# A change to a kernel

A Trainium2 kernel in raw Bass. Each change is traced through the code before it is run; then its result is given, and at the end why.

## The inputs

From the reference program:

~~~python
D_MODEL = 1024
BATCH = 1
SEQ = 256
DEPTH = 1
MEM_LEN = 256
EPS = 1e-6
DA_HEADS = 4
DA_QK_DIM = 64
DA_V_DIM = 2 * DA_QK_DIM
DA_WIDTH = DA_HEADS * DA_V_DIM
QK_WIDTH = DA_HEADS * 2 * DA_QK_DIM
POOL_WINDOWS = (2, 4, 8, 16)
POOL_GROUPS = len(POOL_WINDOWS)
POOL_WIDTH = D_MODEL - DA_WIDTH
POOL_GROUP_DIM = POOL_WIDTH // POOL_GROUPS
MIX_WIDTH = DA_WIDTH + POOL_WIDTH
IN_WIDTH = 2 * QK_WIDTH + DA_WIDTH + POOL_WIDTH
ROPE_THETA = 500000.0
ROPE_DIM = DA_QK_DIM // 4
BLOCK_Q = 128
X_HEADS = 4
X_HEAD_DIM = D_MODEL // X_HEADS
D_FF = -(-(8 * D_MODEL) // (3 * 256)) * 256
DEPTH_2 = 2
RET_HEADS = 4
RET_DK = 128
RET_DV = 128
RET_CHUNK = 128
ROPE_BASE = 10000.0
NSA_HEADS = 8
NSA_KV_GROUPS = 2
NSA_HPG = NSA_HEADS // NSA_KV_GROUPS
NSA_HD = 64
CMP_BLOCK = 32
CMP_STRIDE = 16
SLC_BLOCK = 64
N_SELECT = 8
FORCED_LOCAL = 2
FORCE_BONUS = 1.0e4
WINDOW = 512
Q_BLOCK = 128
HGRN_HEADS = 8
HGRN_DK = D_MODEL // HGRN_HEADS
HGRN_DV = D_MODEL // HGRN_HEADS
HGRN_CHUNK = 64
def setup_inputs(seed=0):
    out = dict(first_inputs(seed))
    for name, value in second_inputs(seed + 1).items():
        if name != "x":
            out[name + "_2"] = value
    return out
def setup_inputs(seed=0):
    import zlib
    import numpy as np
    out = dict(_drawn_inputs(seed))
    spreads = {}
    factors = {'lambda_k1': 2.851,
     'lambda_q2': 3.004,
     'g_subln': 4.361,
     'g_mix_post': 3.166,
     'g_x_pre': 3.662,
     'g_x_post': 11.748,
     'g_ffn_pre': 9.649,
     'g_ffn_post': 20.283,
     'cmp_pos_k_2': 33.501,
     'cmp_w1_k_2': 3.064,
     'cmp_w2_k_2': 2.983,
     'cmp_pos_v_2': 18.45,
     'hgrn_norm_g_2': 67.453,
     'norm_mix_g_2': 2.974,
     'norm_ffn_g_2': 7.033}
    for name, (base, spread) in spreads.items():
        noise = np.random.default_rng([zlib.crc32(name.encode()), seed]).standard_normal(out[name].shape)
        drawn = base * np.exp(spread * noise) if base else spread * noise
        out[name] = __import__('jax').numpy.asarray(drawn.astype(out[name].dtype))
    for name, factor in factors.items():
        out[name] = (out[name] * factor).astype(out[name].dtype)
    return out
~~~

## The kernel

This version passes the check below. Parts that the changes do not touch are left out, as marked.

~~~python
import math
from contextlib import ExitStack
import numpy as np
import concourse.bass as bass
from concourse import mybir
ALU = mybir.AluOpType
ACT = mybir.ActivationFunctionType
AX = mybir.AxisListType.X
F32 = mybir.dt.float32
F32R = mybir.dt.float32r
I32 = mybir.dt.int32
P = 128
D = 1024
S = 256
NT = S // P
# ... lines 16 to 22 left out
RING = 4
SLOT = UNIT + 4
HEADS_NSA = 8
LAM_INIT = 0.8 - 0.6 * math.exp(-0.3 * 0)
NCMP = S // 16 - 1
# ... lines 28 to 57 left out
for _name in POWS:
    POW_COL[_name] = slice(_at, _at + POW_N.get(_name, 1))
# ... lines 60 to 63 left out
for _name, _n in [("ident", 128), ("half", 8), ("zeros", 128), ("causal", 128), ("cmpmask", NT * NCMP),
                  ("cmpvalid", NT), ("rot64", 128), ("rot128", 128), ("invfreq", 1)]:
# ... lines 66 to 79 left out
    at = 0
# ... lines 81 to 86 left out
def build(nc, stream, x_in, mem_in, pos_in, gains_in, rows_in, consts_in, poolm_in, wpool_in, retm_in,
# ... lines 88 to 90 left out
    def sem(name):
        if name not in sems:
            sems[name] = ctx.enter_context(nc.semaphore(name))
        return sems[name]
    def sb(stack, name, shape, dt=F32):
        return stack.enter_context(nc.sbuf_tensor("s_" + name, shape, dt))
    with ctx:
# ... lines 98 to 104 left out
        cst = sb(ctx, "cst", [P, N_CONST])
        gains = sb(ctx, "gains", [P, N_GAIN])
        gb = sb(ctx, "gb", [P, D])
        ms = sb(ctx, "ms", [P, N_POW])
        rstd = sb(ctx, "rstd", [P, N_POW])
        cmax = sb(ctx, "cmax", [P, 16])
# ... lines 111 to 116 stand in the diff
        def gain(name, k=0):
            a, _ = GAIN[name]
            return gains[:, a + k:a + k + 1]
        ident = const("ident")
        mask_full = cst[:, CONST["zeros"][0]:CONST["zeros"][0] + 256]
        a_ = ExitStack()
# ... lines 123 to 155 left out
        rv = sb(b_, "rv", [P, NT, 512])
        rg = sb(b_, "rg", [P, NT, 512])
        nqT = sb(b_, "nqT", [P, 4, S])
        kc2 = y[:].rearrange("p t n -> p (t n)")[:, 1024:2048].rearrange("p (k g n) -> p k g n", k=2, g=2)
        ksT = sb(b_, "ksT", [P, 2, 2, S])
        vsw = sb(b_, "vsw", [P, NT, 256])
# ... lines 162 to 165 left out
        vcm = sb(b_, "vcm", [16, 2, 64])
        pc = sb(b_, "pc", [P, HEADS_NSA * NT, NCMP])
        braw = sb(b_, "braw", [P, 2, 512])
        rcos = sb(b_, "rcos", [P, S])
        rsin = sb(b_, "rsin", [P, S])
        retd = sb(b_, "retd", [P, 4, 384])
        on = sb(b_, "on", [P, NT * 4, P])
        rp = sb(b_, "rp", [P, 2, 384])
        b2 = ExitStack()
        w1 = sb(b2, "w1", [P, 2, 16, 64])
        blk = y[:].rearrange("p t n -> p (t n)")[:, 0:4 * NCMP * 16].rearrange("p (k g n j) -> p k g n j", k=2,
# ... lines 177 to 183 stand in the diff
        gT = npT[0:NG_COLS, 0, 0, 0:S]
        pcT = y[0:16, :, :].rearrange("p t (k n) -> p (t k) n", n=P)
        b4.close()
        osq = braw[:].rearrange("p a (b n) -> p (a b) n", n=P)
        b_.close()
        c_ = ExitStack()
# ... lines 190 to 196 left out
        at = sb(c_, "at", [P, 8, 3, P])
# ... lines 198 to 200 left out
        DB = [ctx.enter_context(nc.psum_tensor(f"D{i}", [P, 512], F32)) for i in range(4)]
        TB = [ctx.enter_context(nc.psum_tensor(f"T{i}", [P, 512], F32)) for i in range(2)]
# ... lines 203 to 206 left out
        NORMS = [("g_mix_pre", "x0", None), ("g_mem", "mem", None), ("g_x_pre", "x1", 1),
# ... lines 208 to 222 left out
        banks = {f"{k}{i}": b[i] for k, b in (("G", G), ("D", DB), ("T", TB)) for i in range(len(b))}
        def sum_banks(ph):
            return [banks[k] for k in SUMS[ph]]
        def norm_banks(n):
            if n == 2:
                return [DB[2], DB[3], TB[0], TB[1]]
            ph = {3: "xo", 4: "dn0", 5: "eo", 6: "dn1", 7: "oo"}.get(n)
            return DB if ph is None else [b for k, b in banks.items() if k not in SUMS[ph]]
        def late_kv_bank(j):
            return {5: TB[0], 6: DB[0], 7: DB[1]}[j]
        def wait_sum(eng, ph, c):
            if c < 3:
# ... lines 235 to 240 stand in the diff
        @block.sync
        def _(sp):
            for t in range(NT):
                sp.dma_start(xn[:, t, :], x_in[t * P:(t + 1) * P, :]).then_inc(sem(f"x_in{t}"), 16)
            sp.dma_start(cst[:, 0:CONST_FIRST], consts_in[:, 0:CONST_FIRST]).then_inc(sem("cst_first_in"), 16)
# ... lines 246 to 263 left out
        def _(pool):
# ... lines 265 to 267 left out
            def power(name):
                c, n = POW_COL[name], POW_N.get(name, 1)
                pool.wait_ge(ms_ready, pow_at(name) + 1)
                nc.gpsimd.tensor_tensor(rstd[:, c], ms[:, c], const("half")[:, 0:n],
# ... lines 272 to 321 left out
        def _(act):
            def split(u, i=None):
                if u >= N_UNITS:
                    return
                k = 0 if i is None else i
                act.wait_ge(landed[u % RING], k * 16 + 16 * (u // RING + 1))
                if u >= RING:
                    act.wait_ge(unit_done, k * RING + (u - RING + 1))
                n = KT * NG_COLS if u == NG_UNIT else UNIT
                nc.scalar.activation(whi[:, u % RING, 0:n], raw[:, u % RING, 0:n], ACT.Copy)\
                    .then_inc(hi_ready, 1)
            def norm_squares(n, src, scratch, version=None, parts=range(4)):
                for c in parts:
# ... lines 335 to 338 left out
                    nc.scalar.activation(scratch(c), chunk(src, c), ACT.Square, scale=D ** -0.5,
                                         accum_out=ss[:, 16 + c:17 + c]).then_inc(sem("norm_sq"), 1)
            def norm_hi(n, dst):
                for kt in range(KT):
                    if kt % 2 == 0:
                        act.wait_ge(sem("norm_tr"), 4 * n + kt // 2 + 1)
                    nc.scalar.activation(dst[:, kt, :], halves(norm_banks(n)[kt // 2][:])[:, kt % 2, :], ACT.Copy,
                                         scale=gain(NORMS[n][0], kt)).then_inc(sem("norm_hi"), 1)
# ... lines 347 to 351 left out
            def evac(u, dst, func=ACT.Copy, scale=1.0):
                act.wait_ge(unit_done, u + 1)
                nc.scalar.activation(dst, halves(G[bank(u)][:]), func, scale=scale)\
                    .then_inc(bank_read[bank(u)], 1)
            def rope_raw(j, u, buf, which):
                act.wait_ge(unit_done, u + 1)
                if j >= 2:
                    act.wait_ge(sem("rope_done" + which), j - 1)
                nc.scalar.activation(buf[:, j % 2, :], G[bank(u)][:], ACT.Copy)\
                    .then_inc(sem("rope_raw" + which), 1)
            def post_squares(k0, ph, n):
                for c in range(4):
# ... lines 364 to 366 left out
                    nc.scalar.activation(chunk(y, c), sum_banks(ph)[c][:], ACT.Square, scale=D ** -0.5,
                                         accum_out=ss[:, 24 + c:25 + c]).then_inc(sem("post_sq"), 1)
# ... lines 369 to 371 left out
            def mlp(f):
                u0, p0 = BASE[f"gu{f}"], f * (GU // 2)
                def pair(q, i=None):
# ... lines 375 to 383 left out
                    nc.scalar.activation(dst, halves(hb[:, q % 2, :]), ACT.Copy).then_inc(sem("h_hi"), 1)
# ... lines 385 to 419 left out
            for gp in range(2):
                act.wait_ge(sem("pooled"), gp + 1)
                nc.scalar.activation(sm[:, gp, :, :], halves(DB[gp][:]), ACT.Copy).then_inc(sem("pooled_out"), 1)
            rope_raw(3, u0 + 7, qraw, "_a")
            for g in range(4):
                if g % 2 == 0:
                    act.wait_ge(sem("pool_mix"), g // 2 + 1)
                nc.scalar.activation(xTh[:, 4 + g, :], halves(DB[2 + g // 2][:])[:, g % 2, :], ACT.Copy,
                                     scale=gain("pool_scale", g)).then_inc(sem("pool_hi"), 1)
            split(u0 + 7 + RING)
            act.wait_ge(sem("lam_dots"), 1)
            nc.scalar.activation(small[:, 2:4], small[:, 0:2], ACT.Exp).then_inc(sem("lam_exp"), 1)
            def exps(s):
                kend = P * (s % 2 + 1)
                act.wait_ge(sem("da_max"), s + 1)
                for m in range(2):
                    ins = nc.scalar.activation(sm[:, s % 2, m, 0:kend], sm[:, s % 2, m, 0:kend], ACT.Exp,
                                               bias=small[:, 8 + 2 * (s % 2) + m:9 + 2 * (s % 2) + m],
                                               scale=0.125,
                                               accum_out=small[:, 12 + 2 * (s % 2) + m:13 + 2 * (s % 2) + m])
# ... lines 440 to 454 left out
            for h in range(4):
                kv_evac(h + 1)
                for s in (2 * h, 2 * h + 1):
# ... lines 458 to 461 left out
                    nc.scalar.activation(aT[:, s % 2, 0:n], TB[s % 2][:, 0:n], ACT.Copy).then_inc(sem("aT"), 1)
# ... lines 463 to 472 left out
            for hp in range(2):
                act.wait_ge(sem("da_T"), hp + 1)
                nc.scalar.activation(xTh[:, 2 * hp:2 * hp + 2, :], halves(DB[hp][:]), ACT.Copy,
                                     scale=small[:, 20:21]).then_inc(sem("da_hi"), 1)
# ... lines 477 to 487 left out
            def x_exp(h):
                act.wait_ge(sem("x_max"), h + 1)
                for t in range(NT):
                    ins = nc.scalar.activation(px[:, h % 2, t, :], halves(DB[h % 2][:])[:, t, :], ACT.Exp,
                                               bias=small[:, 24 + 2 * (h % 2) + t:25 + 2 * (h % 2) + t],
                                               scale=0.0625,
                                               accum_out=small[:, 28 + 2 * (h % 2) + t:29 + 2 * (h % 2) + t])
                ins.then_inc(sem("x_exp"), 1)
            def x_T(h):
# ... lines 497 to 499 left out
                nc.scalar.activation(pxT[:, h % 2, :, :], halves(TB[h % 2][:]), ACT.Copy)\
                    .then_inc(sem("x_pT"), 1)
            def x_hi(h):
                act.wait_ge(sem("x_out"), h + 1)
                nc.scalar.activation(xTh[:, 2 * h:2 * h + 2, :], halves(DB[2 + h % 2][:]), ACT.Copy)\
                    .then_inc(sem("x_hi"), 1)
            evac(u0, xqT[:, 0:2, :])
            split(u0 + RING)
            evac(u0 + 1, xqT[:, 2:4, :])
            split(u0 + 1 + RING)
            x_exp(0)
            evac(u0 + 2, xqT[:, 4:6, :])
# ... lines 512 to 514 left out
            evac(u0 + 3, xqT[:, 6:8, :])
# ... lines 516 to 532 left out
            for j in range(2):
                evac(u0 + j, nqT[:, 2 * j:2 * j + 2, :])
                split(u0 + j + RING)
            act.wait_ge(unit_done, u0 + 3)
            for half in range(2):
                for g in range(2):
                    ins = nc.scalar.activation(kc2[64 * half:64 * half + 64, :, g, :],
                                               halves(G[bank(u0 + 2)][64 * g:64 * g + 64, :]), ACT.Copy)
# ... lines 541 to 543 left out
            for half in range(2):
                for g in range(2):
                    ins = nc.scalar.activation(ksT[64 * half:64 * half + 64, :, g, :],
                                               halves(G[bank(u0 + 3)][64 * g:64 * g + 64, :]), ACT.Copy)
            ins.then_inc(bank_read[bank(u0 + 3)], 1)
            split(u0 + 3 + RING)
            evac(u0 + 4, vsw[:])
            split(u0 + 4 + RING)
            act.wait_ge(sem("cmp_hid"), 1)
            for kind in range(2):
                ins = nc.scalar.activation(hid[0:64, kind, :, 0:NCMP],
                                           TB[kind][0:64, 0:2 * NCMP].rearrange("p (g n) -> p g n", g=2),
                                           ACT.Gelu_apprx_tanh)
            ins.then_inc(sem("cmp_gelu"), 1)
            act.wait_ge(unit_done, u0 + 6)
            nc.scalar.activation(gT, G[bank(u0 + 5)][0:NG_COLS, 0:S], ACT.Sigmoid)\
                .then_inc(bank_read[bank(u0 + 5)], 1)
            split(u0 + 5 + RING)
# ... lines 562 to 613 stand in the diff
            nc.scalar.activation(osq, on[:], ACT.Square).then_inc(sem("gn_sq"), 1)
            split(u0 + 13 + RING)
            split(BASE["eo"] + RING)
            for hp in range(2):
                act.wait_ge(sem("ret_T"), hp + 1)
                nc.scalar.activation(xTh[:, 2 * hp:2 * hp + 2, :], halves(DB[hp][:]), ACT.Copy)\
# ... lines 620 to 625 left out
            for j in range(4):
                evac(u0 + j, qd[:, 2 * j:2 * j + 2, :], ACT.Silu)
                split(u0 + j + RING)
            for j in range(4):
# ... lines 630 to 633 left out
                evac(u, kd[:, 2 * j:2 * j + 2, :], ACT.Sigmoid, scale=-1.0)
                split(u + RING)
            for j in range(4):
                evac(u0 + 8 + j, vh[:, :, 256 * j:256 * j + 256], ACT.Copy, scale=DK_HG ** -0.5)
                split(u0 + 8 + j + RING)
            for j in range(4):
                evac(u0 + 12 + j, gh[:, :, 256 * j:256 * j + 256], ACT.Sigmoid)
# ... lines 641 to 647 left out
            def hg_hi(b):
                act.wait_ge(sem("hg_T"), b + 1)
                nc.scalar.activation(xTh[:, 2 * b:2 * b + 2, :], halves(DB[b][:]), ACT.Copy,
                                     scale=gain("hgrn")).then_inc(sem("hg_hi"), 1)
# ... lines 652 to 661 left out
        def _(dve):
            chain = [0]
            def link(ins):
                chain[0] += 1
                ins.then_inc(sem("dve_chain"), 1)
                dve.wait_ge(sem("dve_chain"), chain[0])
            def split(u, i=None):
                if u >= N_UNITS:
                    return
                k = 0 if i is None else i
                dve.wait_ge(hi_ready, k * RING + (u + 1))
                n = KT * NG_COLS if u == NG_UNIT else UNIT
                nc.vector.tensor_tensor(wlo[:, u % RING, 0:n], raw[:, u % RING, 0:n],
                                        whi[:, u % RING, 0:n], ALU.subtract).then_inc(lo_ready, 1)
# ... lines 676 to 678 left out
            def tile_mean(name, t, at_):
                nc.vector.scalar_tensor_tensor(ms[:, POW_COL[f"{name}.{t}"]], ss[:, at_ + 2 * t:at_ + 2 * t + 1],
                                               EPS, ss[:, at_ + 2 * t + 1:at_ + 2 * t + 2], ALU.add, ALU.add)\
# ... lines 682 to 685 left out
            def norm_diag(name, t):
                k = POW_COL[f"{name}.{t}"]
                dve.wait_ge(rstd_ready, pow_at(f"{name}.{t}") + 1)
                nc.vector.tensor_scalar(diag[:, t, :], ident, rstd[:, k], None, ALU.mult)\
# ... lines 690 to 704 left out
            def rope_turn(j, dst, buf, which):
                dve.wait_ge(sem("rope_rot" + which), j + 1)
                sin = sinT if which == "_a" else rsin
                link(nc.vector.tensor_tensor(halves(buf[:, j % 2, :]), halves((TB if which == "_a" else G)[j % 2][:]),
                                             same_rows(sin[:], 2), ALU.mult))
                nc.vector.tensor_tensor(dst, dst, halves(buf[:, j % 2, :]), ALU.add)\
                    .then_inc(sem("rope_done" + which), 1)
            def rope_cos(j, u, dst, which):
                dve.wait_ge(sem("rope_raw" + which), j + 1)
                cos = cosT if which == "_a" else rcos
                nc.vector.tensor_tensor(dst, halves(G[bank(u)][:]), same_rows(cos[:], 2), ALU.mult)\
                    .then_inc(bank_read[bank(u)], 1)
            def post_norm(k0, ph, name, n):
                o = sum_banks(ph)
                def gained(c):
# ... lines 720 to 722 left out
                    if c % 2:
                        link(ins)
# ... lines 725 to 756 left out
            def mlp(f):
                u0, p0 = BASE[f"gu{f}"], f * (GU // 2)
                def pair(q, i=None):
# ... lines 760 to 769 left out
                    at_ = slice(2 * q, 2 * q + 2) if i is None else bass.ds(i * 4 + 2 * q, 2)
# ... lines 771 to 828 left out
            nc.vector.reduce_sum(small[:, 0:2], halves(lam[:, 0:P]), AX).then_inc(sem("lam_dots"), 1)
            link(nc.vector.tensor_scalar(small[:, 20:21], gain("g_subln"), 1.0 - LAM_INIT, None, ALU.mult))
            dve.wait_ge(sem("trig"), 2)
            qk = [qT[:, 0:2, :], qT[:, 2:4, :], kT[:, 0:2, :], kT[:, 2:4, :]]
# ... lines 833 to 850 left out
            def maxes(s):
                kend, b = P * (s % 2 + 1), s % 2
# ... lines 853 to 864 left out
            def probs(s):
                kend, b = P * (s % 2 + 1), s % 2
# ... lines 867 to 874 left out
            def da_copy(s):
                h, t = s // 2, s % 2
                dve.wait_ge(sem("da_out"), s + 1)
                nc.vector.tensor_copy(un[:, t, P * h:P * h + P], TB[t][:, 256:384]).then_inc(sem("da_nat"), 1)
# ... lines 879 to 897 left out
            link(nc.vector.reduce_sum(ss[:, 32:40], sm[:].rearrange("p a b n -> p (a b n)")
                                      .rearrange("p (k n) -> p k n", n=P), AX))
            k = POW_COL["subln"]
            mean_square("subln", ss[:, 32:40], P)
# ... lines 902 to 906 left out
            for hp in range(2):
                dve.wait_ge(sem("da_hi"), hp + 1)
                nc.vector.scalar_tensor_tensor(xTl[:, 2 * hp:2 * hp + 2, :], halves(DB[hp][:]),
                                               small[:, 20:21], xTh[:, 2 * hp:2 * hp + 2, :], ALU.mult,
# ... lines 911 to 921 left out
            def x_max(h):
                dve.wait_ge(sem("x_scores"), h + 1)
                link(nc.vector.reduce_max(small[:, 22:24], halves(DB[h % 2][:]), AX))
                nc.vector.tensor_scalar(small[:, 24 + 2 * (h % 2):26 + 2 * (h % 2)], small[:, 22:24], -0.0625,
                                        None, ALU.mult).then_inc(sem("x_max"), 1)
            def x_probs(h):
                b = h % 2
                dve.wait_ge(sem("x_exp"), h + 1)
                link(nc.vector.reciprocal(small[:, 32:34], small[:, 28 + 2 * b:30 + 2 * b]))
                for t in range(NT):
                    ins = nc.vector.tensor_scalar(px[:, b, t, :], px[:, b, t, :], small[:, 32 + t:33 + t],
# ... lines 933 to 965 left out
            for half in range(2):
                r = slice(64 * half, 64 * half + 64)
                for kind in range(2):
                    tok = kc2[r, kind, :, :].rearrange("p g (m c two) -> p g m c two", c=8, two=2)
                    for a in range(2):
                        term = cmps[r, 16 * kind + 8 * a:16 * kind + 8 * a + 8]
                        ins = nc.vector.tensor_tensor(
                            blk[r, kind, :, :, 8 * a:8 * a + 8], tok[:, :, a:a + NCMP, :, half],
                            term.rearrange("p (a b c) -> p a b c", a=1, b=1).broadcast_to([64, 2, NCMP, 8]), ALU.add)
# ... lines 975 to 979 left out
            qk = [rqT[:, 0:2, :], rqT[:, 2:4, :], rkT[:, 0:2, :], rkT[:, 2:4, :]]
            rope_cos(0, u0 + 6, qk[0], "_b")
            dve.wait_ge(sem("cmp_kv"), 1)
            for half in range(2):
                nc.vector.tensor_copy(kcm[64 * half:64 * half + 64, :, 0:NCMP],
                                      TB[0][0:64, 64:64 + 32].rearrange("p (g n) -> p g n", g=2)[:, :, 0:NCMP])
            nc.vector.tensor_copy(vcm[0:NCMP, :, :],
                                  TB[1][0:NCMP, 64:192].rearrange("p (g n) -> p g n", g=2))\
                .then_inc(sem("cmp_out"), 1)
            dve.wait_ge(sem("gates_T"), 1)
            nc.vector.tensor_copy(gat[:], G[1][:, 0:NT * NG_COLS].rearrange("p (t n) -> p t n", t=NT))\
# ... lines 991 to 1027 stand in the diff
                ins = nc.vector.tensor_tensor(
                    pc[:, 8 * par:8 * par + 8, :].rearrange("p (h t) n -> p h (t n)", t=2),
                    TB[par][:, 256:256 + 8 * NCMP].rearrange("p (h n) -> p h n", h=4),
                    same_rows(cst[:, a0:a0 + 2 * NCMP], 4), ALU.add)
            link(ins)
# ... lines 1033 to 1040 stand in the diff
            link(nc.vector.reduce_sum(ss[:, 0:16], pc[:], AX))
            link(nc.vector.reciprocal(ss[:, 0:16], ss[:, 0:16]))
            link(nc.vector.tensor_tensor(ss[:, 0:16].rearrange("p (a h t) -> p a h t", a=2, t=2),
                                         ss[:, 0:16].rearrange("p (a h t) -> p a h t", a=2, t=2),
                                         gate0.rearrange("p t (h a) -> p a h t", a=2), ALU.mult))
            nc.vector.tensor_tensor(pc[:], pc[:], same_cols(ss[:, 0:16], NCMP), ALU.mult)\
                .then_inc(sem("cmp_probs"), 1)
            split(u0 + 6 + RING)
# ... lines 1049 to 1073 stand in the diff
                    dve.wait_ge(sem("ret_out"), h - 1)
                nc.vector.tensor_tensor(rp[:, h % 2, :], DB[h % 2][:, 0:384], retd[:, h, :], ALU.mult)\
                    .then_inc(sem("ret_probs"), 1)
            def ret_copy(h):
                dve.wait_ge(sem("ret_out"), h + 1)
                nc.vector.tensor_copy(on[:].rearrange("p (t h) n -> p h t n", t=2)[:, h, :, :],
                                      halves(TB[h % 2][:, 0:256])).then_inc(sem("ret_nat"), 1)
# ... lines 1081 to 1083 left out
            n_lo(3)
# ... lines 1085 to 1091 left out
            link(nc.vector.reduce_sum(ss[:, 40:48], on[:], AX))
            link(nc.vector.tensor_scalar(ss[:, 40:48], ss[:, 40:48], 1.0 / P, None, ALU.mult))
            nc.vector.tensor_tensor(on[:], on[:], same_cols(ss[:, 40:48], P), ALU.subtract)\
                .then_inc(sem("gn_centred"), 1)
            dve.wait_ge(sem("gn_sq"), 1)
            link(nc.vector.reduce_sum(ss[:, 48:56], osq, AX))
            k = POW_COL["gn"]
            mean_square("gn", ss[:, 48:56], P, 1e-5)
            link(nc.vector.tensor_tensor(on[:], on[:], rg[:].rearrange("p t (h n) -> p (t h) n", n=P),
# ... lines 1101 to 1105 left out
            for hp in range(2):
                dve.wait_ge(sem("ret_hi"), hp + 1)
                nc.vector.tensor_tensor(xTl[:, 2 * hp:2 * hp + 2, :], halves(DB[hp][:]),
                                        xTh[:, 2 * hp:2 * hp + 2, :], ALU.subtract).then_inc(sem("ret_lo"), 1)
# ... lines 1110 to 1123 left out
            def merge(idx, hg):
                dve.wait_ge(sem("hg_prod"), 2 * idx + hg + 1)
                q4, k4 = qd[:, 4 * hg:4 * hg + 4, :], kd[:, 4 * hg:4 * hg + 4, :]
                if idx == 0:
# ... lines 1128 to 1131 left out
                s = LEVELS[idx - 1]
# ... lines 1133 to 1144 left out
                dve.wait_ge(sem("hg_merged"), 2 * idx + hg + 1)
            def keep(idx, hg):
                if idx == 8:
                    dve.wait_ge(sem("hg_prod"), 2 * idx + hg + 1)
# ... lines 1149 to 1152 left out
                for t in range(NT):
                    dst, mask = at[:, 4 * hg:4 * hg + 4, t, :], same_rows(hgm[:, idx, :], 4)
                    if idx == 0:
                        ins = nc.vector.copy_predicated(dst, mask, DB[2 * hg + t][:].rearrange(
                            "p (h n) -> p h n", h=4))
                    else:
                        s = LEVELS[idx - 1]
# ... lines 1160 to 1164 left out
            for idx in range(9):
                for hg in range(2):
                    if idx < 8:
                        merge(idx, hg)
                    keep(idx, hg)
                if idx < 6:
                    split(u0 + 8 + idx + RING)
# ... lines 1172 to 1178 left out
            def hg_gated(b):
                t, hh = b % 2, 4 * (b // 2)
                dve.wait_ge(sem("hg_sq"), b + 1)
                ins = nc.vector.reduce_sum(
                    ss[:, 4 * b:4 * b + 4], kd[:, 2 * b:2 * b + 2, :].rearrange("p a (c n) -> p (a c) n", n=P),
# ... lines 1184 to 1191 left out
            def hg_scaled(half):
                k = POW_COL[f"hg{half}"]
                dve.wait_ge(rstd_ready, pow_at(f"hg{half}") + 1)
                dve.wait_ge(sem("hg_gated"), 2 * half + 2)
# ... lines 1196 to 1226 left out
        def _(pe):
# ... lines 1228 to 1239 left out
            def columns(u, act_h, act_l, ready=None):
# ... lines 1241 to 1257 left out
            def rows(u, act_h, act_l, ready=None, o=None):
# ... lines 1259 to 1268 left out
            def unit(u, kind, act_h=None, act_l=None, **kw):
                act_h = xTh if act_h is None else act_h
                act_l = xTl if act_l is None else act_l
                wait_unit(u)
                wait_bank(u)
                kind(u, act_h, act_l, **kw).then_inc(unit_done, 1)
            def late_kv(j):
                wait_unit(LATE_UNIT[j])
                rows(LATE_UNIT[j], memTh, memTl, o=late_kv_bank(j)).then_inc(unit_done, 1)
# ... lines 1278 to 1313 left out
            def rotate(j, m, buf, which):
                pe.wait_ge(sem("rope_raw" + which), j + 1)
                if which == "_b":
                    o, u = G[j % 2], BASE["ev"] + 6 + j
                    pe.wait_ge(bank_read[j % 2], bank_reads(u + 1)[j % 2])
                else:
                    o = TB[j % 2]
                    if j >= 2:
                        pe.wait_ge(sem("rope_done" + which), j - 1)
                nc.tensor.matmul(o[:], const(m), buf[:, j % 2, :], start=True, stop=True)\
                    .then_inc(sem("rope_rot" + which), 1)
            def mlp(f):
                u0, p0, n = BASE[f"gu{f}"], f * (GU // 2), [3, 5, 7][f]
                def pair(q, i=None):
                    k = 0 if i is None else i
                    for c, read in ((0, "silu_made"), (1, "h_made")):
# ... lines 1330 to 1334 left out
                        columns(u, xTh, xTl, ready=(sem("xT_ready"), KT * n) if first else None)\
# ... lines 1336 to 1348 left out
            unit(u0, rows, ready=(sem("xT_ready"), 0))
# ... lines 1350 to 1383 left out
            def da_scores(s):
                h, t = s // 2, s % 2
                kend = P * (t + 1)
# ... lines 1387 to 1430 left out
            def head_transposes(src, waits, signal, pairs, first=0):
                pe.wait_ge(*waits)
                for hp in range(first, first + pairs):
                    for h in (2 * hp, 2 * hp + 1):
                        for t in range(NT):
                            ins = nc.tensor.transpose(DB[hp][:, S * (h % 2) + P * t:S * (h % 2) + P * t + P],
                                                      src(t, h), ident)
# ... lines 1438 to 1463 left out
            def x_transposes(h):
# ... lines 1465 to 1467 left out
                for mt in range(2):
                    for t in range(NT):
                        ins = nc.tensor.transpose(TB[h % 2][:, S * mt + P * t:S * mt + P * t + P],
                                                  px[:, h % 2, t, P * mt:P * mt + P], ident)
# ... lines 1472 to 1482 left out
            unit(u0, columns, ready=(sem("xT_ready"), 16))
            unit(u0 + 1, columns)
            x_scores(0)
            unit(u0 + 2, columns)
            x_scores(1)
            x_transposes(0)
            unit(u0 + 3, columns)
# ... lines 1490 to 1512 left out
            def ret_out(h):
# ... lines 1514 to 1516 left out
                c = slice(P * h, P * h + P)
                o = TB[h % 2]
                nc.tensor.matmul(o[:, 0:P], rp[:, h % 2, 0:P], rv[:, 0, c], start=True, stop=True)
                nc.tensor.matmul(o[:, P:2 * P], rp[:, h % 2, P:2 * P], rv[:, 0, c], start=True, stop=False)
                nc.tensor.matmul(o[:, P:2 * P], rp[:, h % 2, 2 * P:3 * P], rv[:, 1, c], start=False, stop=True)\
                    .then_inc(sem("ret_out"), 1)
            unit(u0, columns, ready=(sem("xT_ready"), 32))
            for j in range(1, 4):
                unit(u0 + j, columns)
            unit(u0 + 4, rows)
            pe.wait_ge(sem("cmp_blocks"), 1)
            pe.wait_ge(sem("w1_in"), 16)
            for kind in range(2):
                for j in range(16):
                    ins = nc.tensor.matmul(TB[kind][0:64, 0:2 * NCMP].rearrange("p (g n) -> p g n", g=2),
                                           w1[:, kind, j, :], blk[:, kind, :, :, j], start=(j == 0), stop=(j == 15))
            ins.then_inc(sem("cmp_hid"), 1)
            unit(u0 + 5, gates)
            unit(u0 + 6, columns)
            pe.wait_ge(bank_read[1], bank_reads(u0 + 6)[1])
            for t in range(NT):
                ins = nc.tensor.transpose(G[1][:, NG_COLS * t:NG_COLS * t + NG_COLS], gT[:, P * t:P * t + P],
                                          ident[0:NG_COLS, 0:NG_COLS])
            ins.then_inc(sem("gates_T"), 1)
            pe.wait_ge(sem("cmp_gelu"), 1)
            nc.tensor.matmul(TB[0][0:64, 64:96].rearrange("p (g n) -> p g n", g=2)[:, :, 0:NCMP],
                             cmps[0:64, 32:96], hid[0:64, 0, :, 0:NCMP], start=True, stop=True)
            for g in range(2):
# ... lines 1545 to 1559 stand in the diff
                pe.wait_ge(sem("n_probs"), s + 1)
                if t == 0 and h >= 1:
                    pe.wait_ge(sem("npT_a"), h)
                    pe.wait_ge(sem("npT_b"), h)
# ... lines 1564 to 1598 stand in the diff
                r = slice(64 * par, 64 * par + 64)
                for t in range(NT):
                    c = 256 + (2 * hp + t) * NCMP
                    ins = nc.tensor.matmul(TB[par][:, c:c + NCMP], nqT[r, hp, P * t:P * t + P],
                                           kcm[r, g, 0:NCMP], start=True, stop=True)
            ins.then_inc(sem("cmp_scores"), 1)
            rotate(0, "rot128", braw, "_b")
            pe.wait_ge(sem("gates_read"), 1)
# ... lines 1607 to 1635 stand in the diff
                if h < 2:
                    ret_scores(h + 2)
            for b in range(2):
                pe.wait_ge(bank_read[b], bank_reads(BASE["eo"])[b])
            pe.wait_ge(sem("n_lo"), 4)
            sum_unit("eo", 0, nh, nl, 0)
            sum_unit("eo", 1, nh, nl, 2)
# ... lines 1643 to 1650 left out
            unit(u0, columns, ready=(sem("xT_ready"), 48))
            for j in range(1, 8):
                unit(u0 + j, columns)
            def level(idx, hg):
                if idx == 0 and hg == 0:
# ... lines 1656 to 1658 left out
                if idx >= 1:
                    pe.wait_ge(sem("hg_merged"), 2 * (idx - 1) + hg + 1)
                if idx >= 1:
                    pe.wait_ge(sem("hg_kept"), 2 * (idx - 1) + hg + 1)
                for h in range(4 * hg, 4 * hg + 4):
                    c = P * (h % 4)
                    if idx == 8:
                        ins = nc.tensor.matmul(DB[2 * hg][:, c:c + P], kd[:, h, 0:P], qd[:, h, P:S],
                                               start=True, stop=True)
                    else:
                        for t in range(NT):
                            tk = slice(P * t, P * t + P)
                            if idx == 0:
                                queries, w = qd[:, h, tk], P
                            else:
                                queries, w = second_blocks(qd[:, h, tk], LEVELS[idx - 1]), P // 2
# ... lines 1675 to 1678 left out
            for idx in range(9):
                for hg in range(2):
                    level(idx, hg)
                if idx < 8:
                    unit(u0 + 8 + idx, rows)
# ... lines 1684 to 1686 left out
            for b in range(4):
                t = b % 2
                for h in range(4 * (b // 2), 4 * (b // 2) + 4):
                    o, c = DB[b][:, P * (h % 4):P * (h % 4) + P], slice(P * h, P * h + P)
# ... lines 1691 to 1696 left out
            keep_clock(TB[0], 2)
# ... lines 1698 to 1705 left out
def _constants():
# ... lines 1707 to 1709 left out
        at, n = CONST[name]
        cf[:, at:at + n] = a
    put("ident", np.eye(P))
    put("causal", np.where(p[None, :] <= p[:, None], 0.0, NEG))
    t = np.arange(S)
    ends = np.arange(NCMP) * 16 + 31
    m = np.where(ends[None, :] <= t[:, None], 0.0, NEG).reshape(NT, P, NCMP)
    put("cmpmask", m.transpose(1, 0, 2).reshape(P, NT * NCMP))
# ... lines 1718 to 1727 left out
    put("rot128", r128)
# ... lines 1729 to 1733 left out
    put("half", -0.5)
    pool = np.zeros((P, 4, 3 * P))
    for g, w in enumerate(POOL_WINDOWS):
# ... lines 1737 to 1792 left out
        at, n = GAIN[name]
# ... lines 1794 to 1825 left out
~~~

## The check

Each version is built for the chip and then run in the instruction-level simulator with its race detector on. The run must end, and the outputs must be finite and agree with the reference within bounds. A version can fail by a data race, a semaphore race, a deadlock, NaN or inf, wrong values, a read of memory that it has not written, or a refusal by the build. The simulator fills memory that was never written with NaN and refuses most reads of bytes that still belong to an earlier tile.

## Change 1, to the kernel above

~~~diff
--- before.py
+++ after.py
@@ -111,6 +111,7 @@
         ss = sb(ctx, "ss", [P, 64])
         small = sb(ctx, "small", [P, 64])
         diag = sb(ctx, "diag", [P, NT, P])
+        nmax, nbias, nsum = ss[:, 32:40], ss[:, 56:64], small[:, 34:42]
         def const(name):
             a, n = CONST[name]
             return cst[:, a:a + n]
@@ -177,7 +178,7 @@
                                                                               g=2, j=16)
         b2.close()
         b4 = ExitStack()
-        nsm = sb(b4, "nsm", [P, 2, 2, S])
+        nsm = sb(b4, "nsm", [P, 2, 2, 2, S])
         npT = sb(b4, "npT", [P, 2, 2, 384])
         nh = sb(b4, "nh", [P, 4, S], F32R)
         nl = sb(b4, "nl", [P, 4, S], F32R)
@@ -235,6 +236,10 @@
                 eng.wait_ge(sem("sum_done"), 3 * list(SUMS).index(ph) + c + 1)
             else:
                 eng.wait_ge(unit_done, sum_at(ph, N_OF[ph] - 1) + 1)
+        def n_score_bank(h, t):
+            return DB[h % 2][:] if t else DB[3][:, S * (h % 2):S * (h % 2) + S]
+        def n_out_bank(hp):
+            return DB[2][:, S * (hp % 2):S * (hp % 2) + S]
         def chunk(t_, c):
             return t_[:, c // 2, 512 * (c % 2):512 * (c % 2) + 512]
         block = ctx.enter_context(nc.Block())
@@ -562,52 +567,54 @@
             rope_raw(0, u0 + 6, braw, "_b")
             split(u0 + 6 + RING)
             def n_exp(s):
-                t = s % 2
+                h, t = s // 2, s % 2
                 kend = P * (t + 1)
                 act.wait_ge(sem("n_max"), s + 1)
                 for br in range(2):
-                    ins = nc.scalar.activation(nsm[:, t, br, 0:kend], nsm[:, t, br, 0:kend], ACT.Exp,
-                                               bias=small[:, 34 + 4 * t + br:35 + 4 * t + br], scale=0.125,
-                                               accum_out=small[:, 44 + 4 * t + br:45 + 4 * t + br])
+                    at_ = 4 * (h % 2) + 2 * t + br
+                    ins = nc.scalar.activation(nsm[:, h % 2, t, br, 0:kend], nsm[:, h % 2, t, br, 0:kend], ACT.Exp,
+                                               bias=nbias[:, at_:at_ + 1], scale=0.125,
+                                               accum_out=nsum[:, at_:at_ + 1])
                 ins.then_inc(sem("n_exp"), 1)
             def n_hi(hp):
                 act.wait_ge(sem("n_out"), 2 * hp + 2)
-                nc.scalar.activation(nh[:, hp, :], DB[2 + hp % 2][:, 0:S], ACT.Copy)\
+                nc.scalar.activation(nh[:, hp, :], n_out_bank(hp), ACT.Copy)\
                     .then_inc(sem("n_hi"), 1)
             def pcT_half(b):
                 act.wait_ge(sem("cmp_tr"), b + 1)
                 nc.scalar.activation(pcT[0:NCMP, 4 * b:4 * b + 4, :],
-                                     DB[2 + b % 2][0:NCMP, :].rearrange("p (k n) -> p k n", k=4), ACT.Copy)\
+                                     DB[2][0:NCMP, :].rearrange("p (k n) -> p k n", k=4), ACT.Copy)\
                     .then_inc(sem("pcT"), 1)
-            n_exp(0)
-            n_exp(1)
+            def npT_slc(h):
+                act.wait_ge(sem("n_tr"), 2 * h + 2)
+                if h >= 2:
+                    act.wait_ge(sem("n_out"), 2 * (h // 2))
+                nc.scalar.activation(npT[:, h % 2, 0, :], TB[0][:, 0:384], ACT.Copy)\
+                    .then_inc(sem("npT_a"), 1)
+            for s in range(4):
+                n_exp(s)
             act.wait_ge(sem("cmp_shift"), 1)
             nc.scalar.activation(pc[:], pc[:], ACT.Exp, scale=0.125).then_inc(sem("cmp_exp"), 1)
             rope_raw(1, u0 + 7, braw, "_b")
             split(u0 + 7 + RING)
             pcT_half(0)
             pcT_half(1)
-            for h in range(8):
-                act.wait_ge(sem("n_tr"), 2 * h + 2)
-                if h >= 2:
-                    act.wait_ge(sem("n_out"), h - 1)
-                nc.scalar.activation(npT[:, h % 2, 0, :], TB[0][:, 0:384], ACT.Copy)\
-                    .then_inc(sem("npT_a"), 1)
-                if h == 0:
-                    pcT_half(2)
-                    pcT_half(3)
-                if h < 7:
-                    n_exp(2 * h + 2)
-                    n_exp(2 * h + 3)
-                u = u0 + 8 + h
-                if h < 2:
-                    rope_raw(2 + h, u, braw, "_b")
-                elif h < 4:
-                    evac(u, rv[:, :, 256 * (h - 2):256 * (h - 1)])
-                if h < 5:
-                    split(u + RING)
-                if h % 2 == 1:
-                    n_hi(h // 2)
+            for p in range(4):
+                for h in (2 * p, 2 * p + 1):
+                    npT_slc(h)
+                    if h < 2:
+                        pcT_half(2 + h)
+                    if h < 6:
+                        n_exp(2 * h + 4)
+                        n_exp(2 * h + 5)
+                    u = u0 + 8 + h
+                    if h < 2:
+                        rope_raw(2 + h, u, braw, "_b")
+                    elif h < 4:
+                        evac(u, rv[:, :, 256 * (h - 2):256 * (h - 1)])
+                    if h < 5:
+                        split(u + RING)
+                n_hi(p)
             for j in range(2):
                 evac(u0 + 12 + j, rg[:, :, 256 * j:256 * j + 256], ACT.Silu)
             act.wait_ge(sem("gn_centred"), 1)
@@ -991,37 +998,38 @@
                 .then_inc(sem("gates_read"), 1)
             dve.wait_ge(sem("gates_read"), 1)
             def n_max(s):
-                t = s % 2
-                kend = P * (t + 1)
-                dve.wait_ge(sem("n_scores"), s + 1)
-                if s >= 2:
-                    dve.wait_ge(sem("n_tr"), s - 1)
+                h, t = s // 2, s % 2
+                kend, at_ = P * (t + 1), 4 * (h % 2) + 2 * t
+                dve.wait_ge(sem("n_scores"), h // 2 + 1)
+                if h >= 2:
+                    dve.wait_ge(sem("n_tr"), s - 3)
+                o = n_score_bank(h, t)
                 for br in range(2):
                     ins = nc.vector.tensor_tensor_reduce(
-                        nsm[:, t, br, 0:kend], DB[t][:, 256 * br:256 * br + kend],
+                        nsm[:, h % 2, t, br, 0:kend], o[:, kend * br:kend * br + kend],
                         mask_full[:, 2 * P - kend:2 * P], 1.0, BIG_NEG, ALU.add, ALU.max,
-                        small[:, 56 + 2 * t + br:57 + 2 * t + br])
+                        nmax[:, at_ + br:at_ + br + 1])
                 link(ins)
-                nc.vector.tensor_scalar(small[:, 34 + 4 * t:36 + 4 * t], small[:, 56 + 2 * t:58 + 2 * t], -0.125,
+                nc.vector.tensor_scalar(nbias[:, at_:at_ + 2], nmax[:, at_:at_ + 2], -0.125,
                                         None, ALU.mult).then_inc(sem("n_max"), 1)
             def n_probs(s):
                 h, t = s // 2, s % 2
-                kend = P * (t + 1)
+                kend, at_ = P * (t + 1), 4 * (h % 2) + 2 * t
                 dve.wait_ge(sem("n_exp"), s + 1)
-                link(nc.vector.reciprocal(small[:, 52:54], small[:, 44 + 4 * t:46 + 4 * t]))
+                link(nc.vector.reciprocal(small[:, 52:54], nsum[:, at_:at_ + 2]))
                 link(nc.vector.tensor_tensor(
                     small[:, 54:56], small[:, 52:54],
                     gat[:, t, 8:24].rearrange("p (b h) -> p h b", b=2)[:, h, :], ALU.mult))
                 for br in range(2):
-                    ins = nc.vector.tensor_scalar(nsm[:, t, br, 0:kend], nsm[:, t, br, 0:kend],
+                    ins = nc.vector.tensor_scalar(nsm[:, h % 2, t, br, 0:kend], nsm[:, h % 2, t, br, 0:kend],
                                                   small[:, 54 + br:55 + br], None, ALU.mult)
                 ins.then_inc(sem("n_probs"), 1)
             def n_lo(hp):
                 dve.wait_ge(sem("n_hi"), hp + 1)
-                nc.vector.tensor_tensor(nl[:, hp, :], DB[2 + hp % 2][:, 0:S], nh[:, hp, :],
+                nc.vector.tensor_tensor(nl[:, hp, :], n_out_bank(hp), nh[:, hp, :],
                                         ALU.subtract).then_inc(sem("n_lo"), 1)
-            n_max(0)
-            n_max(1)
+            for s in range(4):
+                n_max(s)
             dve.wait_ge(sem("cmp_scores"), 1)
             a0 = CONST["cmpmask"][0]
             for par in range(2):
@@ -1033,8 +1041,8 @@
             link(nc.vector.reduce_max(cmax[:], pc[:], AX))
             nc.vector.tensor_tensor(pc[:], pc[:], same_cols(cmax[:], NCMP), ALU.subtract)\
                 .then_inc(sem("cmp_shift"), 1)
-            n_probs(0)
-            n_probs(1)
+            for s in range(2):
+                n_probs(s)
             gate0 = gat[:, :, 0:8]
             link(nc.vector.tensor_tensor(gate0, gate0, same_cols(const("cmpvalid"), 8), ALU.mult))
             dve.wait_ge(sem("cmp_exp"), 1)
@@ -1049,25 +1057,30 @@
             rope_turn(0, qk[0], braw, "_b")
             rope_cos(1, u0 + 7, qk[1], "_b")
             split(u0 + 7 + RING)
-            for h in range(8):
+            def npT_win(h):
                 dve.wait_ge(sem("n_tr"), 2 * h + 2)
                 if h >= 2:
-                    dve.wait_ge(sem("n_out"), h - 1)
+                    dve.wait_ge(sem("n_out"), 2 * (h // 2))
                 nc.vector.tensor_copy(npT[:, h % 2, 1, :], TB[1][:, 0:384]).then_inc(sem("npT_b"), 1)
-                if h < 7:
-                    n_max(2 * h + 2)
-                    n_max(2 * h + 3)
-                if h < 3:
-                    rope_turn(1 + h, qk[1 + h], braw, "_b")
-                if h < 7:
-                    n_probs(2 * h + 2)
-                    n_probs(2 * h + 3)
-                if h < 2:
-                    rope_cos(2 + h, u0 + 8 + h, qk[2 + h], "_b")
-                if h < 5:
-                    split(u0 + 8 + h + RING)
-                if h % 2 == 1 and h < 7:
-                    n_lo(h // 2)
+            for s in range(2, 4):
+                n_probs(s)
+            for p in range(4):
+                for h in (2 * p, 2 * p + 1):
+                    npT_win(h)
+                    if h < 6:
+                        n_max(2 * h + 4)
+                        n_max(2 * h + 5)
+                    if h < 3:
+                        rope_turn(1 + h, qk[1 + h], braw, "_b")
+                    if h < 6:
+                        n_probs(2 * h + 4)
+                        n_probs(2 * h + 5)
+                    if h < 2:
+                        rope_cos(2 + h, u0 + 8 + h, qk[2 + h], "_b")
+                    if h < 5:
+                        split(u0 + 8 + h + RING)
+                if p < 3:
+                    n_lo(p)
             def ret_decay(h):
                 dve.wait_ge(sem("ret_scores"), h + 1)
                 if h >= 2:
@@ -1545,15 +1558,21 @@
                 ins = nc.tensor.matmul(TB[1][0:NCMP, 64 + 64 * g:128 + 64 * g], hid[0:64, 1, g, 0:NCMP],
                                        cmps[0:64, 96:160], start=True, stop=True)
             ins.then_inc(sem("cmp_kv"), 1)
-            def n_scores(s):
-                h, t = s // 2, s % 2
-                kend, g = P * (t + 1), h // 4
-                r = slice(64 * (h % 2), 64 * (h % 2) + 64)
-                if s >= 2:
-                    pe.wait_ge(sem("n_max"), s - 1)
-                for br in range(2):
-                    ins = nc.tensor.matmul(DB[t][:, 256 * br:256 * br + kend], nqT[r, h // 2, P * t:P * t + P],
-                                           ksT[r, br, g, 0:kend], start=True, stop=True)
+            def n_scores(p):
+                g = p // 2
+                if p >= 1:
+                    pe.wait_ge(sem("n_max"), 4 * p)
+                for h, t, brs in ((2 * p, 0, (0, 1)), (2 * p, 1, (0,)), (2 * p + 1, 1, (0,)), (2 * p, 1, (1,)),
+                                  (2 * p + 1, 1, (1,)), (2 * p + 1, 0, (0, 1))):
+                    r, kend = slice(64 * (h % 2), 64 * (h % 2) + 64), P * (t + 1)
+                    if h % 2 and t == 0:
+                        pe.wait_ge(sem("n_first"), p + 1)
+                    for br in brs:
+                        ins = nc.tensor.matmul(n_score_bank(h, t)[:, kend * br:kend * br + kend],
+                                               nqT[r, p, P * t:P * t + P], ksT[r, br, g, 0:kend],
+                                               start=True, stop=True)
+                    if h % 2 == 0 and t == 0:
+                        ins.then_inc(sem("n_first"), 1)
                 ins.then_inc(sem("n_scores"), 1)
             def n_transposes(s):
                 h, t = s // 2, s % 2
@@ -1564,35 +1583,35 @@
                 for br in range(2):
                     for b in range(t + 1):
                         c = P * t + P * b
-                        ins = nc.tensor.transpose(TB[br][:, c:c + P], nsm[:, t, br, P * b:P * b + P], ident)
+                        ins = nc.tensor.transpose(TB[br][:, c:c + P], nsm[:, h % 2, t, br, P * b:P * b + P], ident)
                 ins.then_inc(sem("n_tr"), 1)
-            def n_out(h):
-                g, hp, par = h // 4, h // 2, h % 2
-                r = slice(64 * par, 64 * par + 64)
-                pe.wait_ge(sem("npT_a"), h + 1)
-                pe.wait_ge(sem("npT_b"), h + 1)
-                if hp >= 2 and par == 0:
-                    pe.wait_ge(sem("n_lo"), hp - 1)
-                o = DB[2 + hp % 2]
-                idx = 8 * par + 2 * hp
+            def n_out(p):
+                g = p // 2
+                pe.wait_ge(sem("npT_a"), 2 * p + 2)
+                pe.wait_ge(sem("npT_b"), 2 * p + 2)
+                if p >= 1:
+                    pe.wait_ge(sem("n_lo"), p)
+                o, half = n_out_bank(p), (slice(0, 64), slice(64, 128))
                 for br in range(2):
                     c = P * br + 64 * g
-                    nc.tensor.matmul(o[r, 0:S], vsw[:, 0, c:c + 64], npT[:, h % 2, br, 0:S],
-                                     start=(br == 0), stop=False)
-                    nc.tensor.matmul(o[r, P:S], vsw[:, 1, c:c + 64], npT[:, h % 2, br, S:S + P],
-                                     start=False, stop=False)
-                nc.tensor.matmul(o[r, 0:S], vcm[0:NCMP, g, :], pcT[0:NCMP, idx:idx + 2, :]
-                                 .rearrange("p a n -> p (a n)"), start=False, stop=True)\
-                    .then_inc(sem("n_out"), 1)
+                    for par, r in enumerate(half):
+                        nc.tensor.matmul(o[r, 0:S], vsw[:, 0, c:c + 64], npT[:, par, br, 0:S],
+                                         start=(br == 0), stop=False)
+                    for par, r in enumerate(half):
+                        nc.tensor.matmul(o[r, P:S], vsw[:, 1, c:c + 64], npT[:, par, br, S:S + P],
+                                         start=False, stop=False)
+                for par, r in enumerate(half):
+                    idx = 8 * par + 2 * p
+                    nc.tensor.matmul(o[r, 0:S], vcm[0:NCMP, g, :], pcT[0:NCMP, idx:idx + 2, :]
+                                     .rearrange("p a n -> p (a n)"), start=False, stop=True)\
+                        .then_inc(sem("n_out"), 1)
             def cmp_transposes(b):
-                if b >= 2:
-                    pe.wait_ge(sem("pcT"), b - 1)
-                o = DB[2 + b % 2]
+                if b >= 1:
+                    pe.wait_ge(sem("pcT"), b)
                 for k in range(4):
-                    ins = nc.tensor.transpose(o[0:NCMP, P * k:P * k + P], pc[:, 4 * b + k, :], ident)
+                    ins = nc.tensor.transpose(DB[2][0:NCMP, P * k:P * k + P], pc[:, 4 * b + k, :], ident)
                 ins.then_inc(sem("cmp_tr"), 1)
             n_scores(0)
-            n_scores(1)
             pe.wait_ge(sem("cmp_out"), 1)
             for h in range(8):
                 par, hp, g = h % 2, h // 2, h // 4
@@ -1607,29 +1626,29 @@
             unit(u0 + 7, columns)
             pe.wait_ge(sem("cmp_probs"), 1)
             cmp_transposes(0)
-            cmp_transposes(1)
-            for h in range(8):
-                if h < 7:
-                    n_scores(2 * h + 2)
-                    n_scores(2 * h + 3)
-                n_transposes(2 * h)
-                n_transposes(2 * h + 1)
-                if h == 0:
-                    cmp_transposes(2)
-                    cmp_transposes(3)
-                if h < 3:
-                    rotate(1 + h, "rot128", braw, "_b")
-                if h < 6:
-                    if h < 4:
-                        pe.wait_ge(sem("rope_done_b"), h + 1)
-                    unit(u0 + 8 + h, columns if h < 2 else rows)
-                if h == 0:
+            for p in range(4):
+                if p < 3:
+                    n_scores(p + 1)
+                if p == 0:
+                    cmp_transposes(1)
+                for h in (2 * p, 2 * p + 1):
+                    n_transposes(2 * h)
+                    n_transposes(2 * h + 1)
+                    if h < 2:
+                        cmp_transposes(2 + h)
+                    if h < 3:
+                        rotate(1 + h, "rot128", braw, "_b")
+                    if h < 6:
+                        if h < 4:
+                            pe.wait_ge(sem("rope_done_b"), h + 1)
+                        unit(u0 + 8 + h, columns if h < 2 else rows)
+                if p == 0:
                     pe.wait_ge(sem("pcT"), 4)
-                if h == 7:
+                if p == 3:
                     pe.wait_ge(sem("n_max"), 16)
                     ret_scores(0)
                     ret_scores(1)
-                n_out(h)
+                n_out(p)
             pe.wait_ge(bank_read[bank(u0 + 11)], bank_reads(u0 + 12)[bank(u0 + 11)])
             for h in range(4):
                 ret_out(h)
~~~

### Trace

1. The diff, in order.
- Names `nmax = ss[:,32:40]`, `nbias = ss[:,56:64]`, `nsum = small[:,34:42]`.
- `nsm` gains a head-parity dimension, from 4096 to 8192 bytes per partition.
- `n_score_bank`: t=1 in DB[h%2], t=0 in halves of DB[3]. `n_out_bank`: halves of DB[2].
- ACT: `n_exp` re-indexed, four ahead; `n_hi` and `pcT_half` on DB[2]; `npT_slc` waits `n_out`; loop by pairs.
- DVE: `n_max`, `n_probs`, `n_lo`, `npT_win` likewise.
- PE: `n_scores(p)` does a pair with a new semaphore `n_first`; `n_out(p)` interleaves two heads; `cmp_transposes` uses only DB[2]; loop by pairs.

2. Shapes. For t=0, kend=128, so the branches use columns 0:128 and 128:256 of one DB[3] half. For t=1, kend=256 and they use 0:256 and 256:512 of DB[0] or DB[1]. Each matmul fits one bank, and `n_max` reads with the same `kend * br`. `nqT[r, p, ...]` and g=p//2 equal the old h//2 and h//4. `at_ = 4*(h%2)+2*t` gives 0,2,4,6, inside eight columns.

3. Do two row tiles write one bank at once? Even heads use rows 0:64, odd heads 64:128. DB[0] gets only even heads and DB[1] only odd. DB[3] gets both, even t=0 first, odd t=0 last. The skill's PSUM page says different row tiles may not be in one bank together. The odd t=0 matmuls follow `pe.wait_ge(sem("n_first"), p + 1)`, and the increment is on the last even t=0 matmul. It was issued earlier on PE, so there is no self-lock. For the next pair, `n_max >= 4*p` orders the old odd DB[3] write before the new even one.

4. Do DVE reads of the scores meet PE writes? `n_max(s)` waits `n_scores >= h//2+1`, incremented after the pair's last matmul. `n_scores(1)` waits `n_max` 4, (2) waits 8, (3) waits 12. Each `n_max` increment follows the linked reductions. `ret_scores` on DB[0]/DB[1] follows `n_max` 16. Ordered on all trips.

5. The first write of DB[3] is now earlier, at `n_scores(0)`. The earlier readers are the post-norm reads of the `dn0` sum; `unit(u0, columns, ready=(sem("xT_ready"), 32))` needs the normalized input, which is made after them. The body of `columns` is left out, though its units must consume all eight k tiles before anything later. The operands: `cmp_gelu` was waited on PE, and ACT wrote `nqT` and `ksT` before it in its FIFO. Printed lines support this.

6. DB[2] in the compression phase. `cmp_transposes(b)` waits `pcT >= b`, so (1) waits 1, (2) waits 2, (3) waits 3. `pcT_half(b)` waits `cmp_tr >= b+1`. `n_out(0)` comes after `pe.wait_ge(sem("pcT"), 4)`. The four transposes fill four 128-column pieces. No overlap of PE write with ACT read.

7. DB[2] in `n_out`. p=0 uses 0:256, p=1 256:512. The halves share a bank, so does `n_out(1)` meet `n_hi(0)` or `n_lo(0)`? It waits `n_lo >= 1`, and `n_lo(0)` waits `n_hi >= 1`; p=3 waits 3. Does the start flag of the second head erase the first's open group? The heads write partitions 0:64 and 64:128, separate quadrants, and the zero region is bank × written quadrants. In each quadrant the order stays start over 0:S, then accumulations. The start at p+1 clears bits for the other half, whose group is finished and already evacuated.

8. Row tiles in `n_out`: `vsw` contracts 128 partitions, `vcm[0:NCMP]` contracts 15 from row 0. They share the first row strip, and the two heads differ only in columns and quadrants. The wide and narrow contractions already succeeded each other on one output. No disjoint row-tile pair appears.

9. `npT` reuse. h=2 writes slot 0 after `n_out >= 2`, h=3 the same, h=4 after 4, h=7 after 6. `n_out(p)` increments twice in PE order, the second after both heads. `n_out(p)` waits `npT_a` and `npT_b >= 2p+2`. The TB banks remain guarded by `npT_a/b >= h` before head h's transposes. Closed.

10. `nsm` and statistics reuse. s=4 writes slot (0,0), last read by transposes(0): `n_tr >= s-3 = 1`. s=15 waits 12, covering transposes(11). `nbias` of s-4 was read by `n_exp(s-4)`, earlier than `n_probs(s-4)` and `n_tr`. `nsum` is rewritten by `n_exp(s)` after `n_max(s)`, so after `n_probs(s-4)`. `nmax` passes through `link` before `tensor_scalar`; `reciprocal` and the gate product are linked too. `nbias` is written before `n_exp`, `nsum` by `accum_out` before `n_probs`. The printed lines put no live value in `ss[:,32:40]`: subln's use is finished, gn's is 40:56. Columns 56:64 of `ss` and 40:42 of `small` show no other printed user.

11. Deadlock, first trips. PE: scores(0), compression scores, unit u0+7, `cmp_transposes(0)`, scores(1) after `n_max` 4. DVE runs n_max(0..3) at once on `n_scores` 1; ACT exps 0..3 follow. `cmp_transposes(1)` needs `pcT` 1, which ACT gives without PE's later work. ACT's `pcT_half(1)` precedes `npT_slc(0)`, and PE issues transposes(1) before `n_transposes(0)`. `cmp_transposes(2)` then needs `pcT` 2: present. DVE h=0: n_max(4),(5) need `n_scores` 2, already issued; rope_turn(1) needs rotate(1), issued after `cmp_transposes(2)`; n_probs(4),(5) need exps after `pcT_half(2)`. Unit u0+8 needs `rope_done_b` 1 from rope_turn(0). No loop.

12. h=1: `n_probs` 3,4 precede the DVE loop. rotate(2) needs rope_raw(2) and rope_cos(2), both in h=0. Unit u0+9 needs rope_turn(1). `n_out(0)` needs `npT` 2; then n_hi(0), n_lo(0). Middle trip p=1: scores(2) needs `n_max` 8, from n_max(6),(7) in h=1; transposes(4) needs n_probs(4), from h=0; rotate(3) and `rope_done_b` 3 have sources in h=1, `rope_done_b` 4 from rope_turn(3) in h=2. Units u0+12,u0+13 find their banks released by evac of u0+10,u0+11.

13. Last trip: n_probs(14),(15) come at h=5, so transposes(14) can run. `npT_win(7)` needs `n_tr` 16 and `n_out` 6, from `n_out(2)`. `n_out(3)` needs `n_lo` 3, at the end of DVE's p=2. n_hi(3) and the kept `n_lo(3)` drain, and "eo" waits `n_lo` 4.

14. Addresses. `b4` reopens the space of `w1` (8192 bytes), now all under `nsm`. Its first write is n_max(0), after `n_scores`, issued on PE after the `w1` matmuls. `gT` inside `npT` moves up 4096 bytes; PE reads it for `gates_T` before any transpose that lets `npT_slc(0)` overwrite it. The growth is 4096 bytes; the total cannot be formed since allocations are left out.

15. Legality: new operands are fp32 PSUM or SBUF slices, VectorE has one PSUM tensor input each, no GpSimd touches them.

16. Nothing traced fails. The riskiest new access is two row tiles sharing DB[3], closed by `pe.wait_ge(sem("n_first"), p + 1)`; next is DB[2] shared by consecutive pairs, closed by `n_lo >= p`. What remains is the unseen SBUF total and hidden users of the new columns. The forecast is a pass.

Verdict before the run: it passes the check (chance of passing: 85 in 100).

### Result

The version passed the check. It also gave the right result on a Trainium2 chip.

## Why change 1 passed

A near version failed with a data race:

~~~text
PsumBankConflict: PSUM bank conflict (core 0): PE WRITE(D3) and the earlier PE WRITE(D3) both use PSUM bank 5, partitions 0-31, and nothing orders them: the earlier instruction is PE instruction #3023 and engine PE is only synchronized with PE instructions through #2968. PSUM collision: two Tensor Engine matmuls from different row tiles (stationary operands at SBUF partitions 0 and 64, tiling mode 64x128) write the same PSUM bank quadrant (partitions 0-127 and 0-127) without ordering. The PE array runs different row tiles of one tiling mode concurrently; on trn2 this is NRT error 1004 (PSUM_COLLISION) at 4 or more fp32 columns per matmul and silently wrong sums at 1-2 columns.
[cut]
~~~

From that version to this one:

~~~diff
--- before.py
+++ after.py
@@ -1566,8 +1566,12 @@
                                   (2 * p + 1, 1, (1,)), (2 * p + 1, 0, (0, 1))):
                     r, kend = slice(64 * (h % 2), 64 * (h % 2) + 64), P * (t + 1)
+                    if h % 2 and t == 0:
+                        pe.wait_ge(sem("n_first"), p + 1)
                     for br in brs:
                         ins = nc.tensor.matmul(n_score_bank(h, t)[:, kend * br:kend * br + kend],
                                                nqT[r, p, P * t:P * t + P], ksT[r, br, g, 0:kend],
                                                start=True, stop=True)
+                    if h % 2 == 0 and t == 0:
+                        ins.then_inc(sem("n_first"), 1)
                 ins.then_inc(sem("n_scores"), 1)
             def n_transposes(s):
~~~

The easiest place to break is DB[3]. `n_score_bank` puts the t=0 scores of both heads there: even heads contract `nqT` rows 0:64, odd heads rows 64:128. Separate column halves do not help, because both matmuls write partitions 0-127 of one bank.

The deciding rule comes from the message, and the skill's PSUM page agrees: different row tiles of one tiling mode run concurrently, so they may not write one bank quadrant without ordering.

The line that holds it is `pe.wait_ge(sem("n_first"), p + 1)` before the odd t=0 matmuls. Its increment sits on the last even t=0 matmul, so it marks completion. The near version lacked both lines. The checker named two PE writes to D3, from stationary operands at partitions 0 and 64, in mode 64x128, with PE synchronized only through #2968 while the earlier write was #3023. The printed part does not name the later instruction; likely it is an odd t=0 score matmul following the even ones of its pair.

The next pair's even write is ordered by `pe.wait_ge(sem("n_max"), 4 * p)`. DB[0] gets only even heads' scores here and DB[1] only odd heads'. Before the change, two heads did alternate in DB[t], and `pe.wait_ge(sem("n_max"), s - 1)` ordered them.

The trace in hindsight. The forecast was right. Step 3 decided it: it asked whether two row tiles meet in DB[3] and closed this with the `n_first` wait, the very line the near version lacked. Recounted: the `n_max` waits are 4, 8 and 12; `npT` reuse waits `n_out` 2, 4 and 6; `nsm` goes from 4096 to 8192 bytes.

Step 5 rested on left-out lines, the body of `columns` and the contents of `SUMS`, so "Printed lines support this" holds only in part. Steps 10 and 14 left open hidden users of the new `ss` and `small` columns and the SBUF total. The pass settles that the kernel fits and that the checker finds no conflict there. The chip run gave the right result.

To carry over. When a change puts score matmuls with stationary operands at partitions 0 and 64 into one PSUM bank, check for a completion wait between the two row tiles' writes, even if their columns differ and both sit on the PE queue.
